# A change to a kernel

A Trainium2 kernel in raw Bass. Each change is traced through the code before it is run; then its result is given, and at the end why.

## The inputs

From the reference program:

~~~python
D_MODEL = 1024
BATCH = 1
SEQ = 512
DEPTH = 1
CHUNK = 64
N_META = 16
Q_BLOCK = 128
EPS = 1e-6
NEG_INF = -1e30
ROPE_BASE = 10000.0
FOX_HEADS = 8
FOX_HEAD_DIM = D_MODEL // (2 * FOX_HEADS)
FOX_WIDTH = FOX_HEADS * FOX_HEAD_DIM
MLA_HEADS = 8
MLA_NOPE_DIM = 64
MLA_ROPE_DIM = 32
MLA_V_DIM = D_MODEL // (2 * MLA_HEADS)
MLA_Q_RANK = D_MODEL // 4
MLA_KV_RANK = D_MODEL // 8
MLA_QK_DIM = MLA_NOPE_DIM + MLA_ROPE_DIM
MLA_WIDTH = MLA_HEADS * MLA_V_DIM
D_MIX = FOX_WIDTH + MLA_WIDTH
IN_SPLITS = (FOX_WIDTH, FOX_WIDTH, FOX_WIDTH, FOX_HEADS, FOX_WIDTH,
             MLA_Q_RANK, MLA_KV_RANK, MLA_ROPE_DIM, MLA_WIDTH)
D_IN = sum(IN_SPLITS)
CTX_LEN = 256
GRID_W = 64
D_MIX_2 = D_MODEL
HEAD_DIM = 64
ATT_HEADS = 8
ATT_KV_HEADS = 2
GQA_GROUP = ATT_HEADS // ATT_KV_HEADS
D_ATT = ATT_HEADS * HEAD_DIM
D_ATT_KV = ATT_KV_HEADS * HEAD_DIM
ATT_SCALE = HEAD_DIM ** -0.5
ROPE_THETA = 10000.0
ROPE_PAIRS = HEAD_DIM // 4
RWKV_HEADS = 8
RWKV_HEAD = 64
D_DECAY_LORA = 64
def setup_inputs(seed=0):
    out = dict(first_inputs(seed))
    for name, value in second_inputs(seed + 1).items():
        if name != "x":
            out[name + "_2"] = value
    return out
def setup_inputs(seed=0):
    import zlib
    import numpy as np
    out = dict(_drawn_inputs(seed))
    spreads = {}
    factors = {'q_norm': 4.3,
     'kv_norm': 2.828,
     'ctx_2': 4.161,
     'c_ctx_2': 3.316,
     'b_ada_2': 7.604,
     'q_gain_2': 8.0,
     'k_gain_2': 8.0,
     'decay_up_2': 8.0,
     'iclr_a0_2': 5.594,
     'iclr_up_2': 3.306,
     'k_k_2': 3.521,
     'k_a_2': 3.224,
     'lnx_g_2': 8.0,
     'lnx_b_2': 54.134,
     'ln1_b_2': 2.947,
     'ln2_b_2': 2.918}
    for name, (base, spread) in spreads.items():
        noise = np.random.default_rng([zlib.crc32(name.encode()), seed]).standard_normal(out[name].shape)
        drawn = base * np.exp(spread * noise) if base else spread * noise
        out[name] = __import__('jax').numpy.asarray(drawn.astype(out[name].dtype))
    for name, factor in factors.items():
        out[name] = (out[name] * factor).astype(out[name].dtype)
    return out
~~~

## The kernel

This version passes the check below. Parts that the changes do not touch are left out, as marked.

~~~python
from contextlib import ExitStack
import concourse.bass as bass
from concourse import mybir
F32 = mybir.dt.float32
U32 = mybir.dt.uint32
BF16 = mybir.dt.bfloat16
ALU = mybir.AluOpType
ACT = mybir.ActivationFunctionType
AX = mybir.AxisListType.X
P = 128
D = 1024
KT = D // P
# ... lines 13 to 22 left out
BANK = 512
EPS1, LN_EPS, GN_EPS, L2_EPS = 1e-6, 1e-5, 64e-5, 1e-12
ALPHA = 2.0 ** 0.25
# ... lines 26 to 30 left out
for _name, _w in (("ident", 128), ("ident2", 64), ("causal", 128), ("mcos", 80), ("msin", 80),
# ... lines 32 to 52 left out
(LOAD, FIRST, PROJ1, FOX, MLAPREP, MLA, OUT1, MOD, PROJ2, QTURN, GQA, RWKV, RWPOST, OUT2, ROUTE, EXPERTS,
 FINAL) = range(17)
N_SCAN = 27
LIVES = [
    ("kept", KEPT, LOAD, FINAL), ("const", NCONST - KEPT, LOAD, RWPOST), ("vec", NVEC, LOAD, FINAL), ("small", 624, LOAD, FINAL),
# ... lines 58 to 64 left out
    ("qrot", 3 * 512, PROJ2, QTURN),
# ... lines 66 to 70 left out
    ("mod", 96, LOAD, FINAL), ("csil", 16, LOAD, PROJ1), ("adarow", 4 * 512, LOAD, PROJ1), ("ctx", 2 * D, MLA, MOD), ("lnx", 6 * D, OUT1, MOD),
    ("hT", KT * TOK2, OUT1, PROJ2),
    ("gq", 4 * 512, OUT1, QTURN), ("gkv", 6 * 256, OUT1, GQA), ("gsq", 512, PROJ2, QTURN),
    ("gtmp", 2 * 256, PROJ2, QTURN), ("gains", 128, PROJ2, QTURN),
    ("gqT", 8 * 512, QTURN, GQA), ("gkT", TOK2, QTURN, GQA),
    ("raw", 2 * 772, PROJ2, QTURN), ("nbr", 2 * 770, PROJ2, QTURN),
    ("rT", 4 * SEQ, PROJ2, RWPOST), ("kT", 4 * TOK2, PROJ2, RWPOST), ("vT", 4 * TOK2, PROJ2, RWPOST),
    ("wal", TOK2, PROJ2, RWKV), ("gl", TOK2, PROJ2, RWPOST),
    ("mixT2", 4 * 512, GQA, OUT2),
    ("kkT", 4 * TOK2, PROJ2, RWKV), ("kksq", 4 * TOK2, PROJ2, PROJ2), ("kkn", TOK2, PROJ2, QTURN),
    ("lora", 2 * 512, GQA, RWKV), ("gateup", 512, GQA, RWPOST), ("scanc", NSCANC, GQA, RWKV),
# ... lines 82 to 88 stand in the diff
    ("aff", 64, OUT2, ROUTE), ("picked", 48, ROUTE, EXPERTS),
    ("hotT", 2 * 512, EXPERTS, EXPERTS), ("xrows", D, EXPERTS, EXPERTS),
    ("xinT", 2 * KT * P, EXPERTS, EXPERTS), ("xring", 4 * SLOT, OUT2, EXPERTS), ("xlate", SLOT, ROUTE, EXPERTS), ("xlast", SLOT, EXPERTS, EXPERTS),
    ("sg", 512 * 2, EXPERTS, EXPERTS), ("hidT", 2 * 512, EXPERTS, EXPERTS),
    ("ypair", 2 * D, EXPERTS, EXPERTS),
# ... lines 94 to 97 left out
def place():
    def order(t):
        return t[0] != "xring", t[0] not in ("kept", "vec", "small", "mod"), first.index(t[0]) if t[0] in first else 99, -(t[3] - t[2]), -t[1]
# ... lines 101 to 138 left out
U_UP = len(PROJ1_UNITS)
U_OUT, U_IN2, U_OUT2, U_EXP = U_UP + 2, U_UP + 4, U_UP + 10, U_UP + 12
# ... lines 141 to 144 left out
JOBS += [(PROJ2, "gkv", _i, "a") for _i in range(6)]
JOBS += [(PROJ2, "gq", _i, "a") for _i in range(4)]
JOBS += [(PROJ2, "rw", _i, "a") for _i in range(11)] + [(PROJ2, "kksum", 0, "a")]
JOBS += [(PROJ2, "rw", _i, "a") for _i in range(11, 14)]
# ... lines 149 to 157 left out
XSLOTS = ((U_OUT2 - 2) % RING, (U_OUT2 - 1) % RING, 4, 5, 6, 7, U_OUT2 % RING, (U_OUT2 + 1) % RING, 8, 9)
XN = len(XSLOTS)
SCAN_SLOT = (U_OUT2 - 1) % RING
# ... lines 161 to 177 left out
    for kind, e, n in EXP_ORDER:
# ... lines 179 to 183 left out
STAGES = {
    "dve_stage": (
        "small_clear x4_var x0_var x1_var x2_var x3_var mvar_ready flog_ready cq_scaled hs0_var hs1_var ys0_var hs2_var ys1_var hs3_var "
        "ys2_var hs4_var ys3_var hs5_var gvar_ready kkn_ready "
        "yc0 yc1 yvar0 yn0 yvar1 yn1 boosted0 boosted1 yc2 yc3 yvar2 yn2 yvar3 yn3 boosted2 boosted3 z0_var folds_summed f0_var z1_var f1_var z2_var f2_var z3_var f3_var logits_in aff_ready rank_ready  "
        "o0_var o1_mean o2_var o1_var o3_mean o3_var ").split(),
# ... lines 190 to 201 stand in the diff
        ("R1b", 0), ("an", 1), ("ab", 1), ("U0", 0), ("tX0", 1), ("Z1", 1), ("T", 0), ("x1", 1),
        ("rows", 1), ("U1", 0), ("Z2", 1), ("tX1", 1), ("dS1", 0), ("dS2", 0), ("x2", 1), ("lora", 2),
        ("Z3", 1), ("tX2", 1), ("y1", 0), ("x3", 1), ("ak", 1), ("tX3", 1), ("Z4", 1), ("y2", 0),
# ... lines 205 to 211 left out
    "act": (
        ("R1", 0), ("AbT", 1), ("U", 0), ("XT0", 1), ("ArbT", 1), ("Te", 0), ("rowe", 1), ("U1e", 0),
        ("XT1", 1), ("XT2", 1), ("tsg", 2), ("ta", 2), ("XT3", 1), ("Ei", 2), ("vn", 1), ("ya", 0),
# ... lines 215 to 247 left out
def program(nc, w, out):
    at, top = place()
    with ExitStack() as ctx:
        arena = ctx.enter_context(nc.sbuf_tensor("arena", [P, top], F32))
        ring = ctx.enter_context(nc.sbuf_tensor("ring", [P, RING, SLOT], F32))
        halves = ctx.enter_context(nc.sbuf_tensor("halves", [P, NHALF], BF16))
        unit_half, causal_half, outweigh_half = halves[:, 0:128], halves[:, 128:256], halves[:, 256:320]
# ... lines 255 to 260 stand in the diff
                sems[name] = ctx.enter_context(nc.semaphore(name))
            return sems[name]
        def stage(name):
            return sem(next(k for k, v in STAGES.items() if name in v))
        def after(name):
            return stage(name), next(v.index(name) + 1 for v in STAGES.values() if name in v)
        def T(name, lo=0, n=None, p=(0, P)):
            off, size = at[name]
            assert lo + (size - lo if n is None else n) <= size, name
            return arena[p[0]:p[1], off + lo:off + (size if n is None else lo + n)]
# ... lines 271 to 281 left out
        def small(n):
            small_at[0] += n
            assert small_at[0] <= 624
            return T("small", small_at[0] - n, n)
        def bank(b, lo=0, n=BANK, p=(0, P)):
            return PS[p[0]:p[1], b * BANK + lo:b * BANK + lo + n]
        def bc(ap, n):
            return ap.unsqueeze(2).broadcast_to([ap.shape[0], ap.shape[1], n])
        def rep(ap, n):
            return ap.unsqueeze(1).broadcast_to([ap.shape[0], n, ap.shape[1]])
        def unit(i):
            _, k, n = units[i]
            if i < U_EXP:
                return ring[:, i % RING, 0:k * n].rearrange("p (k n) -> p k n", k=k)
            slot = XSLOTS[(i - U_EXP) % XN]
            where = ring[:, slot, :] if slot < RING else T("xlate") if slot == 8 else T("xlast") if slot == 9 else T("xring", (slot - RING) * SLOT, SLOT)
            return where.rearrange("p (k n) -> p k n", k=k)
        ln2 = ring[:, XSLOTS[(6 * EXP - 6) % XN], 0:2 * D]
        SUMS = (4, 6, 0, 2)
        def summed(t):
            return PS[:, SUMS[t] * BANK:(SUMS[t] + 2) * BANK]
# ... lines 303 to 305 left out
        bn_parts = small(12).rearrange("p (c n) -> p c n", n=6)
        bn_both = small(2)
        ln_var, ln_std, ln_rstd, ln_nb = (small(22) for _ in range(4))
        st_sum, st_nmean, st_ss, st_var, st_std, st_rstd, st_nb = (small(6) for _ in range(7))
        nbias, rsum, rinv = (small(32) for _ in range(3))
        gss, gstd, grs = small(44), small(44), small(44)
        mss, mstd, mrs = small(10), small(10), small(10)
        omsc = small(32)
        kah, kao = small(4), small(4)
        wcs = (small(8), small(8))
        yst, yvar, ystd = small(32), small(32), small(32)
        rmx, rsm, rri = small(4), small(4), small(4)
        lscale, unit_col = small(4), small(1)
        m8 = small(8)
        ada_sum = small(16).rearrange("p (b c) -> p b c", b=2)
        block = ctx.enter_context(nc.Block())
        phase_n = {}
        def phase_leave(e):
            e.drain()
            e.sem_inc(sem("phase_left"), 1)
            phase_n[e] = phase_n.get(e, 0) + 1
# ... lines 327 to 333 left out
            def link(ins):
                n[0] += 1
                ins.then_inc(sem(name), 1)
                e.wait_ge(sem(name), n[0])
                return ins
# ... lines 339 to 343 left out
        def unit_wait(pe, i):
            pe.wait_ge(*loaded(i))
        LAST_OF_UNIT = {U_UP: ("mq", 3), U_UP + 1: ("mk", 3), U_IN2: ("gkv", 5), U_IN2 + 1: ("gq", 3),
                        U_IN2 + 2: ("rw", 3), U_IN2 + 3: ("rw", 7), U_IN2 + 4: ("rw", 11), U_IN2 + 5: ("rw", 13)}
        def last_read(i):
# ... lines 349 to 356 left out
            if U_OUT2 <= i < U_EXP:
# ... lines 358 to 363 left out
        def _(sp):
# ... lines 365 to 369 left out
            for i, (src, k, n) in enumerate(units[:U_EXP]):
# ... lines 371 to 377 left out
                if i == UNIT_OF["cqkv"]:
                    sp.dma_start(unit(i)[:, :, 416:424], w["w_in"][0][:, 1536:1544].rearrange("(k p) n -> p k n", p=P))\
                        .then_inc(sem("flog_loaded"), 16)
                sp.dma_start(unit(i)[:, :, 0:416] if i == UNIT_OF["cqkv"] else unit(i), src).then_inc(loaded(i)[0], 16)
            for x, (src, _, _) in enumerate(units[U_EXP:]):
# ... lines 383 to 385 left out
                elif slot == SCAN_SLOT:
# ... lines 387 to 389 left out
                    sp.dma_start(T("ln1"), w["ln1"].broadcast_to([P, 2 * D])).then_inc(sem("ln1_loaded"), 16)
# ... lines 391 to 400 left out
                else:
                    for i, t in enumerate(TILES):
                        sp.wait_ge(sem("xn_ready"), i + 1)
                        sp.dma_start(xn_dram[t * P:(t + 1) * P, :], T("xn", t * D, D)).then_inc(sem("xn_saved"), 16)
                    sp.wait_ge(sem("phase_left"), 4 * 8)
                    sp.wait_ge(sem("rows_in"), 16)
                sp.dma_start(unit(U_EXP + x), src).then_inc(loaded(U_EXP + x)[0], 16)
            sp.wait_ge(sem("down_half"), EXP - 1)
            sp.dma_start(ln2, w["ln2"].broadcast_to([P, 2 * D])).then_inc(sem("ln2_loaded"), 16)
# ... lines 410 to 450 left out
        def att_scores(kind, qt, r):
            lo = 2 * r * BANK + (128 if kind == "gqa" else 248 if qt == 3 else 0)
            return PS[:, lo:lo + att_width(kind, qt)]
        def tails(G):
            return sum(1 for g in range(G + 1) if g >= 2 * PAIRS or g % PAIRS >= 12)
        def att_pe(pe, kind):
            for i in range(PAIRS + 2):
# ... lines 458 to 479 left out
                if 1 <= i < PAIRS + 1:
                    G, qt = BASE[kind] + i - 1, (i - 1) // 4
                    nk = att_chunks(kind, qt)
                    for r in range(2):
# ... lines 484 to 488 left out
                        for c in range(nk):
                            to = bank(4 + r, c * P, P) if c < 4 else bank(6, r * 256 + (c - 4) * P, P)
                            mm = pe.transpose(to, probs[kind][:, G % 2, r, c * P:c * P + P], C("ident"))
                        mm.then_inc(sem("probs_turned"), 1)
                if i >= 2:
# ... lines 494 to 512 left out
                    mm = pe.transpose(bank(7, P, P), scaled[:, G % 2, :], C("ident"))
                    mm.then_inc(sem("pair_done"), 1)
        def att_act(act, kind):
            for i in range(PAIRS + 3):
                if i >= 3:
# ... lines 518 to 521 left out
                    act.activation(factor[:, G % 2, :], bank(7, P, P), ACT.Copy).then_inc(sem("factor_out"), 1)
# ... lines 523 to 532 left out
                if 1 <= i < PAIRS + 1:
# ... lines 534 to 538 left out
                    if nk > 4:
                        n = (nk - 4) * P
                        act.activation(probTs[kind][:, G % 2, :, 512:512 + n],
                                       bank(6).rearrange("p (r n) -> p r n", r=2)[:, :, 0:n], ACT.Copy)\
                            .then_inc(sem("tails_out"), 1)
                    else:
                        act.activation(probTs[kind][:, G % 2, 1, 0:nk * P], bank(5, 0, nk * P), ACT.Copy)\
# ... lines 546 to 692 left out
        def jobs_pe(pe, phase, before=None):
            for n, (ph, name, i, _) in enumerate(JOBS):
                if ph != phase:
                    continue
                if (name, i) in FIRST_OF_UNIT:
                    unit_wait(pe, FIRST_OF_UNIT[(name, i)])
# ... lines 699 to 797 left out
        def jobs_empty(e, which, phase, after=None, behind=None):
# ... lines 799 to 814 left out
        ident = C("ident")
# ... lines 816 to 819 left out
        mod = T("mod").rearrange("p (c v) -> p c v", v=2)
# ... lines 821 to 827 left out
        xn = T("xn").rearrange("p (t d) -> p t d", d=D)
# ... lines 829 to 859 left out
        def pcol(b, d, half=0):
            return (2 * b + d) * BANK + half * 256
        def pair(b, half=0):
            return PS[:, 2 * b * BANK:(2 * b + 2) * BANK].rearrange("p (d n) -> p d n", d=2)[:, :, half * 256:
                                                                                            half * 256 + 256]
        def pair4(b, half=0):
            return PS[:, 2 * b * BANK:(2 * b + 2) * BANK].rearrange("p (d s n) -> p d s n", d=2, n=64)[
                :, :, half * 4:half * 4 + 4, :]
        def pair_wide(b, part):
            return PS[:, 2 * b * BANK:(2 * b + 2) * BANK].rearrange("p (d s n) -> p d s n", d=2, n=128)[
# ... lines 870 to 874 left out
        def masks(name, i=0):
            return C(name, i * 256, 256).rearrange("p (s n) -> p s n", n=64).unsqueeze(1).broadcast_to([P, 2, 4, 64])
# ... lines 877 to 881 left out
        def needs(e, *ops):
            for op, c in ops:
                name, n = SCAN_COUNT.get((op, c), (None, 0))
                if n > waited.get((e, name), 0):
                    e.wait_ge(sem(name), n)
                    waited[e, name] = n
# ... lines 888 to 898 left out
        def rep2(ap, n):
            return ap.unsqueeze(1).broadcast_to([ap.shape[0], n, ap.shape[1], ap.shape[2]])
# ... lines 901 to 915 left out
        def over_head(x, i):
            return per_head(x, i).unsqueeze(3).broadcast_to([P, 4, 2, 64])
        def by_pair(b):
            return bank(b).rearrange("p (j m) -> p j m", j=4)
        def rwkv_pe(pe, mixed):
# ... lines 921 to 940 left out
            def split(x, where, width=64, part=0):
                def block(d, j, q):
                    i, o = half_other(where, j, q)
                    lo = (4 * o + 2 * d + j // 2) * width + part * 64
                    return x[i * 64:i * 64 + 64, lo:lo + 64]
                return block
# ... lines 947 to 950 left out
            def product(b, half, frm, to, lhs, rhs, clear="each", by_direction=False):
                begun = set()
                for j, q, d in heads(frm, to):
# ... lines 954 to 956 left out
                    mm = pe.matmul(PS[i * 64:i * 64 + 64, lo:lo + 64], lhs(d, j, q), rhs(d, j, q),
# ... lines 958 to 961 left out
            def opened_by_unit():
                for q in range(2):
                    lo = pcol(2, q, 0)
                    pe.matmul(PS[:, lo:lo + 256], unit_half, rep(outweigh_half, 4), start=True, stop=True,
                              skip_group_check=True)
            def turned(b, half, src, opens=True):
                for d in range(2):
                    for j2 in range(2):
                        lo = pcol(b, d, half) + j2 * P
                        mm = pe.matmul(PS[:, lo:lo + P], src(d, j2), ident, is_transpose=True, start=(opens and j2 == 0), stop=True,
# ... lines 972 to 977 left out
            def two_products(b, lhs, g):
                n = 2 if g >= 4 else 1
                for j, q, d in heads(A, B):
                    i, o = half_other(B, j, q)
                    lo = (2 * b + o) * BANK + (2 * d + j // 2) * 128
                    mm = pe.matmul(PS[i * 64:i * 64 + 64, lo:lo + 64 * n], whole(W[lhs], A)(d, j, q),
# ... lines 984 to 1018 left out
            for g in range(-2, 12):
                now, near, ahead = g, g + 1, g + 2
                if runs("R1b", now):
                    needs(pe, ("R1a", now), ("al", now), ("Smul", now - 1))
                    signal(product(1, 0, A, A, al_of(now), split(W[f"S{now % 2}"], A), clear="no"), "R1b", now)
# ... lines 1024 to 1034 left out
                if runs("U0", now):
                    needs(pe, ("R1", now), ("XTf", now))
                    signal(product(1, 1, A, B, whole(W["XTf"], A), split(W["R1"], A), clear="bank"), "U0", now)
# ... lines 1038 to 1040 left out
                if runs("tX0", near):
                    needs(pe, ("X0", near), ("vn", near - 1))
# ... lines 1043 to 1046 left out
                if runs("T", now):
                    needs(pe, ("U", now), ("Nf", now), ("XT0", near))
                    signal(product(3, 1, B, A, whole(W["Nf"], B), split(W["U"], B)), "T", now)
# ... lines 1050 to 1053 left out
                if runs("x1", near):
                    needs(pe, ("Zm1", near), ("XT0", near))
                    signal(product(2, 0, A, B, whole(W["XT"], A), split(W["Z"], A)), "x1", near)
# ... lines 1057 to 1059 left out
                    signal(turned(0, 1, pairs_of(W["kd"])), "rows", near)
                if runs("U1", now):
                    needs(pe, ("Te", now))
                    signal(product(1, 1, A, B, whole(W["XTf"], A), split(W["T"], A), clear="no"), "U1", now)
# ... lines 1064 to 1074 stand in the diff
                if runs("tX1", near):
                    needs(pe, ("xa1", near), ("XT0", near))
                    signal(turned(3, 0, pairs_of(W["X"])), "tX1", near)
                if runs("dS1", now):
                    needs(pe, ("rowe", now), ("vn", now), ("U1e", now))
                    signal(product(1, 0, B, A, row_op(now, 1), whole(W["vN"], B), clear="bank"), "dS1", now)
                if runs("dS2", now):
                    needs(pe, ("U1e", now))
                    signal(product(1, 0, B, A, row_op(now, 0), split(W["U"], B), clear="no"), "dS2", now)
                if runs("x2", near):
                    needs(pe, ("Zm2", near), ("XT1", near))
                    signal(product(2, 0, A, B, whole(W["XT"], A), split(W["Z"], A)), "x2", near)
# ... lines 1087 to 1095 left out
                if runs("y1", now):
                    needs(pe, ("rt", now), ("U1e", now), ("Sadd", now), ("Smul", now - 1))
                    signal(product(1, 1, A, A, rt_of(now), split(W[f"S{now % 2}"], A), clear="bank"), "y1", now)
                if runs("x3", near):
                    needs(pe, ("Zm3", near), ("XT2", near))
                    signal(product(2, 0, A, B, whole(W["XT"], A), split(W["Z"], A)), "x3", near)
# ... lines 1102 to 1110 left out
                if runs("y2", now):
                    needs(pe, ("y1", now), ("Ark", now), ("vn", now))
                    signal(product(1, 1, B, A, split(W[f"ArkT{now % 2}"], B), whole(W["vN"], B), clear="no"), "y2", now)
# ... lines 1114 to 1116 left out
                if runs("y3", now):
                    needs(pe, ("ArbM", now), ("U1e", now))
                    signal(product(1, 1, B, A, split(W[f"ArbT{now % 2}"], B), split(W["U"], B), clear="no"), "y3", now)
                if runs("xt4", near):
                    needs(pe, ("Zm4", near), ("XT3", near))
                    signal(product(2, 0, A, A, split(W["Z"], A), whole(W["XT"], A), by_direction=True), "xt4", near)
                if runs("R1a", near):
                    needs(pe, ("Aak", near), ("vn", near), ("Sadd", near - 1), ("ya", near - 1), ("yd", near - 1))
# ... lines 1125 to 1134 stand in the diff
            pe.wait_ge(sem("rw_out"), 2)
            gate(2)
            pe.wait_ge(sem("yn_affine"), 1)
# ... lines 1138 to 1147 left out
        def experts_pe(pe):
            def gather(p):
                pe.wait_ge(sem("rows_in"), 16 * (p + 1))
                for half in range(2):
                    if p >= 1:
                        pe.wait_ge(sem("xin_dve" if half else "xin_act"), p)
                    for k in range(4):
                        f = (4 * half + k) * P
                        mm = pe.transpose(bank(4 + half, k * P, P), T("xrows", f, P), ident)
# ... lines 1157 to 1165 left out
            def gate_up(e, n, u, c):
# ... lines 1167 to 1172 left out
                for k in range(4):
                    x = xinT[:, e // 2 % 2, 4 * n + k, e % 2 * CAP:e % 2 * CAP + CAP]
                    pe.matmul(bank(c, 0, 512, (0, 64)), x, unit(u)[:, k, c * 512:c * 512 + 512],
                              start=(n == 0 and k == 0), stop=(n == 1 and k == 3))
                    mm = pe.matmul(bank(c, 0, 512, (64, 128)), x, unit(u + 1)[:, k, c * 512:c * 512 + 512],
# ... lines 1178 to 1182 left out
            def down(e, u):
                unit_wait(pe, u)
# ... lines 1185 to 1188 left out
                for f in range(8):
                    if f == 4:
                        unit_wait(pe, u + 1)
                    rows = unit(u + f // 4)[:, f % 4, :]
# ... lines 1193 to 1210 left out
            def rows_to_sum(t, n):
                pe.matmul(bank(SUMS[t] + n), ident, x2[:, t, n * 512:n * 512 + 512], start=True, stop=False)
# ... lines 1213 to 1228 left out
            for e in range(EXP + 1):
                if e < EXP:
                    unit_wait(pe, u)
                    unit_wait(pe, u + 1)
# ... lines 1233 to 1248 left out
                if e < EXP:
                    unit_wait(pe, u)
                    unit_wait(pe, u + 1)
# ... lines 1252 to 1263 left out
                dve.tensor_tensor_scan(W["P"][:, 0:256], C("seg", 0, 256), W["sg"][:, 0:256], 0.0, ALU.mult, ALU.add)
                return dve.tensor_tensor_scan(W["P"][:, 256:512][:, ::-1], C("seg", 256, 256)[:, ::-1],
                                              W["sg"][:, 256:512][:, ::-1], 0.0, ALU.mult, ALU.add)
# ... lines 1267 to 1410 left out
        def _(pe):
# ... lines 1412 to 1456 left out
            for t in range(4):
# ... lines 1458 to 1460 left out
                for n in range(2):
                    if t == 0:
                        unit_wait(pe, U_OUT + n)
# ... lines 1464 to 1519 left out
            def turn_u(i):
                t = TILES[i]
                pe.wait_ge(sem("u_ready"), i + 1)
                for k in range(KT):
                    mm = pe.transpose(bank(2 * t + k // 4, k % 4 * P, P), xn[:, t, k * P:k * P + P], ident)
# ... lines 1525 to 1533 left out
            def folds():
                pe.wait_ge(sem("u_left"), 2)
                pe.wait_ge(*after("folds_summed"))
                pe.matmul(bank(2 * TILES[0] + 1, 0, 48), unit_col.broadcast_to([P, P]), T("foldsum"), start=True, stop=True)\
                    .then_inc(stage("lconst_rep"), 1)
# ... lines 1539 to 1554 left out
            for t in range(4):
                at = 64 * (t // 2)
                mm = pe.matmul(bank(2 * TILES[2], t % 2 * P, P, (at, at + EXP)), aff[:, t, :], ident, start=True, stop=True)
            mm.then_inc(stage("aff_turned"), 1)
            for c in range(8):
                mm = pe.matmul(bank(2 * TILES[1] + c // 4, (c % 4) * P, P), mod[:, 40 + c, 0:1].broadcast_to([P, P]), ident,
                               start=True, stop=True)
            mm.then_inc(stage("gt2_rep"), 1)
            pe.wait_ge(*after("rank_ready"))
            for half, (tok, val) in enumerate(((top_tok, top_val), (top_tok, top_other))):
                rows = slice(64 * half, 64 * half + EXP)
                for q in range(2):
                    which = ident[rows, 64 * half + q:64 * half + EXP:2]
# ... lines 1568 to 1570 left out
            mm.then_inc(stage("rank_turned"), 1)
# ... lines 1572 to 1574 left out
        def _(act):
# ... lines 1576 to 1578 left out
            def xT_half(t, A):
                act.wait_ge(sem("x_turned"), t + 2)
                for k in range(4):
                    ins = act.activation(xT[:, k, META + t * P:META + t * P + P], bank(A, k * P, P), ACT.Copy,
# ... lines 1583 to 1624 left out
            for h in range(H):
                act.activation(mkT[64:96, h, :], T("krT", 0, 528, (0, 32)), ACT.Copy)
            jobs_empty(act, "a", MLAPREP)
            act.wait_ge(sem("slot_act"), sum(j[3] == "a" for j in JOBS if j[0] <= MLAPREP))
            for h in range(0, H, 2):
                act.wait_ge(sem("q_turned"), h + 1)
                act.activation(mqT[0:QK, h, :], bank(q_bank(h), 0, 512, (0, QK)), ACT.Copy, scale=MLA_SCALE)
# ... lines 1632 to 1636 left out
            def hT_half(i):
                act.wait_ge(sem("h_turned"), i + 1)
                v, A = (1, 6 - 2 * i) if i < 2 else (0, 2 * i - 4)
                for k in range(4):
                    ins = act.activation(hT[:, k, i * P:i * P + P], bank(A, k * P, P), ACT.Identity,
                                         scale=omsc[:, 8 * v + k:8 * v + k + 1], bias=mod[:, k, v:v + 1])
# ... lines 1643 to 1645 left out
            for t in range(4):
                act.wait_ge(sem("y_done"), t + 1)
                act.activation(T("junk"), PS[:, t * 1024:t * 1024 + 1024], ACT.Square, accum_out=st_ss[:, t:t + 1])\
# ... lines 1649 to 1667 left out
            jobs_empty(act, "a", PROJ2, last_hT)
            for t in range(6):
# ... lines 1670 to 1672 left out
                for gg in range(2):
                    ins = act.activation(gkD[half:half + 64, gg, t % 3 * P:t % 3 * P + P],
                                         bank(b, 0, P, (gg * 64, gg * 64 + 64)), ACT.Copy)
                if t >= 2:
                    for lo in (0, 64):
                        ins = act.activation(gqT[lo:lo + 64, 0:4, (t - 2) * P:(t - 1) * P],
                                             bank(2 + b, 0, 512, (0, 64)).rearrange("p (j t) -> p j t", j=4),
                                             ACT.Copy, scale=GQA_SCALE)
# ... lines 1681 to 1687 left out
            def first_y(g):
                for d in range(2):
                    y = yacc[:, :, (step_tok(g, d) - CTX) // 64, :].rearrange("p (s o) n -> p o s n", o=2)
                    ins = act.activation(y, pair4(1, 1)[:, :, 2 * d:2 * d + 2, :], ACT.Copy)
# ... lines 1692 to 1707 left out
            for g in range(-2, 12):
                now, near, ahead = g, g + 1, g + 2
                if runs("R1", now):
                    needs(act, ("R1b", now), ("U0", now - 1))
                    signal(act.activation(both("R1"), pair(1, 0), ACT.Copy), "R1", now)
                if now == 11:
                    root_y(1)
                if runs("AbT", near):
                    needs(act, ("ab", near), ("Z4", near - 1), ("Nf", near - 1))
                    signal(act.activation(W["AbT"].rearrange("p (s q n) -> p q s n", q=2, n=64), pair_wide(0, 0), ACT.Copy), "AbT", near)
                if runs("U", now):
                    needs(act, ("U0", now), ("dS2", now - 1), ("y3", now - 1))
                    signal(act.activation(both("U"), pair(1, 1), ACT.Copy), "U", now)
                if runs("XT0", near):
                    needs(act, ("tX0", near), ("XTf", near - 1))
                    signal(act.activation(both("XT"), pair(3, 0), ACT.Copy), "XT0", near)
                if runs("ArbT", near):
                    needs(act, ("ab", near), ("y3", near - 2))
                    signal(act.activation(both4(f"ArbT{near % 2}"), pair_wide(0, 1), ACT.Copy), "ArbT", near)
                if runs("Te", now):
                    needs(act, ("T", now))
                    signal(act.activation(both("T"), pair(3, 1), ACT.Copy), "Te", now)
                if runs("rowe", near):
                    needs(act, ("rows", near), ("dS2", near - 2))
                    for d in range(2):
                        ins = act.activation(bkN[near % 2][:, d], bank(d).rearrange("p (a m) -> p a m", a=2), ACT.Copy)
                    signal(ins, "rowe", near)
                if runs("U1e", now):
                    needs(act, ("U1", now))
                    signal(act.activation(both("U"), pair(1, 1), ACT.Copy), "U1e", now)
# ... lines 1738 to 1740 left out
                if runs("XT1", near):
                    needs(act, ("tX1", near), ("x1", near))
                    signal(act.activation(both("XT"), pair(3, 0), ACT.Copy), "XT1", near)
                if runs("XT2", near):
                    needs(act, ("tX2", near), ("x2", near))
                    signal(act.activation(both("XT"), pair(3, 0), ACT.Copy), "XT2", near)
# ... lines 1747 to 1754 left out
                if runs("XT3", near):
                    needs(act, ("tX3", near), ("x3", near))
                    signal(act.activation(both("XT"), pair(3, 0), ACT.Copy), "XT3", near)
# ... lines 1758 to 1762 left out
                if runs("vn", near):
                    needs(act, ("vnT", near), ("R1a", near - 1), ("dS1", near - 1), ("y2", near - 1))
                    signal(act.activation(both("vN"), pair(3, 0), ACT.Copy), "vn", near)
# ... lines 1766 to 1773 left out
                if runs("kf", ahead):
                    needs(act, ("ta", ahead), ("ak", ahead - 1), ("rows", ahead - 1))
                    for j in range(4):
                        ins = act.activation(both4("kd")[:, :, j, :], both4("a")[:, :, j, :], ACT.Identity, scale=kah[:, j:j + 1],
                                             bias=kao[:, j:j + 1])
# ... lines 1779 to 1786 stand in the diff
            root_y(3)
            affine(2)
            affine(3)
            phase_end(act)
            def u_out(i):
                if i >= 2:
                    act.wait_ge(sem("logits_of"), i - 1)
                for half in range(2):
                    act.wait_ge(sem("u_turned"), 2 * i + half + 1)
                    act.activation(h2T[:, i % 2, 4 * half:4 * half + 4, :], bank(2 * TILES[i] + half).rearrange("p (k t) -> p k t", k=4),
                                   ACT.Copy).then_inc(sem("u_left"), 1)
            def normed_rows(i):
# ... lines 1799 to 1801 left out
                act.activation(xn[:, t, :].rearrange("p (k m) -> p m k", k=KT), x2[:, t, :].rearrange("p (m k) -> p m k", k=KT),
                               ACT.Identity, scale=ln_rstd[:, 10 + i:11 + i], bias=ln_nb[:, 10 + i:11 + i])\
                    .then_inc(sem("xn_ready"), 1)
            for t in range(4):
# ... lines 1806 to 1808 left out
                if t == 2:
                    act.wait_ge(*after("lconst_rep"))
                    act.activation(T("lconst"), bank(2 * TILES[0] + 1, 0, 48), ACT.Copy).then_inc(stage("lconst_ready"), 1)
# ... lines 1812 to 1815 left out
            act.dma_start(T("tokrow"), w["tokrow"].broadcast_to([P, SEQ])).then_inc(sem("late_rows_loaded"), 16)
            act.wait_ge(*after("logits_in"))
            act.activation(T("aff"), T("aff"), ACT.Exp).then_inc(stage("aff_exp"), 1)
            normed_rows(3)
            act.wait_ge(*after("gt2_rep"))
            act.activation(T("grow2"), PS[:, 2 * TILES[1] * BANK:(2 * TILES[1] + 2) * BANK], ACT.Copy).then_inc(stage("gt2_ready"), 1)
            phase_end(act)
            def xin_half(p):
                act.wait_ge(sem("gathered"), 2 * p + 1)
                for k in range(4):
                    ins = act.activation(xinT[:, p % 2, k, :], bank(4, k * P, P), ACT.Identity,
                                         scale=omsc[:, 16 + k:17 + k], bias=mod[:, 24 + k, 0:1])
                ins.then_inc(sem("xin_act"), 1)
            xin_half(0)
            for e in range(EXP + 1):
                if e:
# ... lines 1832 to 1834 left out
                    act.activation(T("hidT", ((e - 1) % 2) * 512, 512), bank(2), ACT.Copy)\
# ... lines 1836 to 1846 left out
            def row_sum(t):
                act.wait_ge(sem("scattered"), 4 * EXP - 8 + 2 * t + 2)
                act.activation(x2[:, t, :], summed(t), ACT.Copy, accum_out=ln_rstd[:, 18 + t:19 + t])\
# ... lines 1850 to 1863 left out
        def _(dve):
            link = chain(dve, "dve_chain")
            dve.memset(T("small"), 1.0).then_inc(stage("small_clear"), 1)
# ... lines 1867 to 1916 left out
            def ada_rows(name, i):
# ... lines 1918 to 1920 left out
                u = unit(UNIT_AT[("ada", a)])
# ... lines 1922 to 1978 left out
            dve.tensor_scalar(omsc[:, 0:8], mod[:, 8:16, 0], 1.0, None, ALU.add)
            dve.tensor_scalar(omsc[:, 8:16], mod[:, 8:16, 1], 1.0, None, ALU.add)
            dve.tensor_scalar(omsc[:, 16:24], mod[:, 32:40, 0], 1.0, None, ALU.add)
            phase_end(dve)
            tmp_rope = [T("rtmp")]
            def rope_q(name, i):
# ... lines 1985 to 1988 left out
                c, s = rep(qcos[:, i, :], 8), rep(qsin[:, i, :], 8)
# ... lines 1990 to 1999 left out
            def hT_half(i):
                dve.wait_ge(sem("h_turned"), i + 1)
                v, A = (1, 6 - 2 * i) if i < 2 else (0, 2 * i - 4)
                for k in range(4, KT):
                    ins = dve.tensor_scalar(hT[:, k, i * P:i * P + P], bank(A + 1, (k - 4) * P, P),
                                            omsc[:, 8 * v + k:8 * v + k + 1], mod[:, k, v:v + 1], ALU.mult, ALU.add)
# ... lines 2006 to 2017 left out
            for t in range(4):
# ... lines 2019 to 2023 left out
                link(dve.scalar_tensor_tensor(out=ytmp[:, t % 2, :], in0=PS[:, t * 1024:t * 1024 + 1024],
# ... lines 2025 to 2049 left out
            def head_tile(t):
                k = gkv[:, t, 0:128].rearrange("p (h n) -> p h n", n=64)
                link(dve.tensor_tensor(k, k, bc(grs[:, 32 + 2 * t:34 + 2 * t], 64), ALU.mult))
                ins = dve.tensor_tensor(k, k, rep(T("gains", 64, 64), 2), ALU.mult)
# ... lines 2054 to 2058 left out
                c, s = rep2(acos[:, t - 2], 2), rep2(asin[:, t - 2], 2)
# ... lines 2060 to 2063 left out
                link(dve.tensor_tensor(q, q, rep(T("gains", 0, 64), 8), ALU.mult))
                for gg in range(2):
# ... lines 2066 to 2068 left out
                    c, s = rep2(acos[:, t - 2], 4), rep2(asin[:, t - 2], 4)
# ... lines 2070 to 2114 left out
            def normed_keys(j):
                dve.wait_ge(sem("kk_spread"), j + 1)
                A = (4 + 2 * (j % 2)) * BANK
                dve.tensor_tensor(kkT[:, j, :], kkT[:, j, :], PS[:, A:A + TOK2], ALU.mult).then_inc(sem("kk_ready"), 1)
# ... lines 2119 to 2144 left out
                                              op0=ALU.mult, op1=ALU.add))
            def logits_out(i):
                dve.wait_ge(sem("logits_of"), i + 1)
# ... lines 2148 to 2160 stand in the diff
                        logit_base(j)
                    logits_out(0)
                c = slice(6 + i, 7 + i)
# ... lines 2164 to 2167 left out
                u = xn[:, t, :].rearrange("p (k m) -> p m k", k=KT)
# ... lines 2169 to 2191 left out
            dve.wait_ge(*after("aff_exp"))
# ... lines 2193 to 2195 left out
            dve.wait_ge(*after("aff_turned"))
# ... lines 2197 to 2214 left out
            dve.wait_ge(*after("rank_turned"))
# ... lines 2216 to 2226 left out
            def place_slots(p):
# ... lines 2228 to 2231 left out
                dve.tensor_scalar(hotT[:, p % 2, :], T("tokrow"), slot_tok[:, p:p + 1], slot_gate[:, p:p + 1],
                                  ALU.is_equal, ALU.mult).then_inc(sem("hotT_ready"), 1)
            def xin_half(p):
                dve.wait_ge(sem("gathered"), 2 * p + 2)
                for k in range(4, 8):
                    ins = dve.tensor_scalar(xinT[:, p % 2, k, :], bank(5, (k - 4) * P, P), omsc[:, 16 + k:17 + k],
                                            mod[:, 24 + k, 0:1], ALU.mult, ALU.add)
                ins.then_inc(sem("xin_dve"), 1)
            def y_out(e):
# ... lines 2241 to 2245 left out
                for n in range(2):
                    g2 = T("grow2", n * 512, 512, (lo, lo + 64))
# ... lines 2248 to 2322 left out
        def _(pool):
# ... lines 2324 to 2328 left out
            pool.tensor_copy(unit_half, C("ident")).then_inc(sem("halves_made"), 1)
# ... lines 2330 to 2347 left out
            pool.dma_start(mqT[QK:QK + 4, :, :], rep(w["chunk_rows"][:, 0:SEQ], 8)).then_inc(sem("side_rows"), 16)
            pool.dma_start(mkT[QK:QK + 4, :, :], rep(w["chunk_rows"][:, SEQ:2 * SEQ + META], 8))\
                .then_inc(sem("side_rows"), 16)
            pool.memset(T("mprob"), 0.0)
            pool.wait_ge(sem("side_rows"), 48)
            phase_end(pool)
            pool.dma_start(T("xres").rearrange("p (t d) -> p t d", d=D), w["x"][0].rearrange("(t p) d -> p t d", p=P))\
# ... lines 2355 to 2360 stand in the diff
            pool.wait_ge(sem("ctx_loaded"), 16)
            phase_end(pool)
            pool.wait_ge(sem("hT_ready"), 6)
            pool.wait_ge(sem("hT_act"), 6)
# ... lines 2365 to 2370 stand in the diff
                if i >= 2:
                    pool.wait_ge(sem("shifted"), i - 1)
# ... lines 2373 to 2378 stand in the diff
            pool.dma_start(lora[64:128], w["iclr_up_2"][0].rearrange("d k n -> k d n")).then_inc(sem("lora_loaded"), 16)
            pool.dma_start(T("scanc"), w["consts"][:, NCONST:NCONST + NSCANC]).then_inc(sem("lora_loaded"), 16)
            pool.dma_start(T("gateup"), w["gate_up_2"][0]).then_inc(sem("gate_loaded"), 16)
            pool.wait_ge(sem("lora_loaded"), 48)
# ... lines 2383 to 2437 left out
            pool.tensor_tensor(folded[:, 0], by_expert, rep(omsc[:, 16:24], EXP), ALU.mult).then_inc(sem("router_folded"), 1)
            pool.tensor_tensor(folded[:, 2], by_expert, rep(mod[:, 24:32, 0], EXP), ALU.mult).then_inc(sem("router_folded"), 1)
            pool.wait_ge(sem("router_folded"), 2)
            pool.tensor_tensor(folded[:, 1], folded[:, 0], rep(T("lncol"), EXP), ALU.mult).then_inc(sem("router_folded"), 1)
            for i, t in enumerate(TILES):
                pool.wait_ge(sem("xn_ready"), i + 1)
                pool.tensor_scalar(x2[:, t, :], x2[:, t, :], ALPHA, None, ALU.mult)
# ... lines 2445 to 2452 left out
def constants():
# ... lines 2454 to 2457 left out
    c["ident"][:] = p == n128
# ... lines 2459 to 2478 left out
        before = (s < o) if d == 0 else (s > o)
# ... lines 2480 to 2532 left out
def kernel(**inputs):
# ... lines 2534 to 2543 left out
    arrays["tokrow"] = np.arange(SEQ, dtype=np.float32)[None, :]
    arrays["gains"] = np.concatenate([inputs["q_gain_2"], inputs["k_gain_2"]], 1)
    w = {n: nc.dram_tensor(n, a.shape, mybir.dt.from_np(a.dtype), kind="ExternalInput").ap()
         for n, a in arrays.items()}
    out = nc.dram_tensor("out", (1, SEQ, D), F32, kind="ExternalOutput").ap()
# ... lines 2549 to 2551 left out
~~~

## The check

Each version is built for the chip and then run in the instruction-level simulator with its race detector on. The run must end, and the outputs must be finite and agree with the reference within bounds. A version can fail by a data race, a semaphore race, a deadlock, NaN or inf, wrong values, a read of memory that it has not written, or a refusal by the build. The simulator fills memory that was never written with NaN and refuses most reads of bytes that still belong to an earlier tile.

## Change 1, to the kernel above

~~~diff
--- before.py
+++ after.py
@@ -82,7 +82,7 @@
     ("yacc", 4 * 512, RWKV, RWPOST), ("scan", N_SCAN * 512, RWKV, RWPOST), ("rwT", 4 * 512, RWKV, OUT2),
 ] + [
     ("x2", 4 * D, RWPOST, FINAL), ("ln1", 2 * D, RWPOST, ROUTE),
-    ("grow", D, RWPOST, ROUTE), ("tokrow", 512, ROUTE, EXPERTS), ("grow2", D, OUT2, EXPERTS),
+    ("gaterow", D, PROJ2, PROJ2), ("tokrow", 512, ROUTE, EXPERTS), ("grow2", D, OUT2, EXPERTS),
     ("xn", 4 * D, OUT2, ROUTE), ("h2T", 2 * D, OUT2, ROUTE), ("router", 128, RWPOST, ROUTE),
     ("lncol", 8, RWPOST, ROUTE), ("folded", 3 * 128, OUT2, ROUTE), ("foldsum", 48, OUT2, ROUTE), ("lconst", 48, OUT2, ROUTE),
     ("lbase", 64, OUT2, ROUTE),
@@ -190,12 +190,12 @@
     "act_stage": (
         "x4_ss x4_std x0_ss x0_std x1_ss x1_std x2_ss x2_std x3_ss x3_std mss_ready mstd_ready logf_ready hs0_std hs1_std ys0_ss ys0_std hs2_std ys1_ss ys1_std "
         "hs3_std ys2_ss ys2_std hs4_std ys3_ss ys3_std hs5_std gstd_ready "
-        "ysq0 ysq1 ystd0 ystd1 gt1_ready ysq2 ysq3 ystd2 ystd3 z0_std f0_std z1_std f1_std lconst_ready z2_std f2_std z3_std f3_std aff_exp gt2_ready  "
+        "ysq0 ysq1 ystd0 ystd1 ysq2 ysq3 ystd2 ystd3 z0_std f0_std z1_std f1_std lconst_ready z2_std f2_std z3_std f3_std aff_exp gt2_ready  "
         "o1_sum o0_std o1_ss o3_sum o2_std o1_std o3_ss o3_std ").split(),
     "pool_stage": (
         "rk0 rk1 rk2 rk3 ").split(),
     "pe_stage": (
-        "bonus0 bonus1 gt1_rep bonus2 bonus3 lconst_rep aff_turned gt2_rep rank_turned ").split(),
+        "bonus0 bonus1 bonus2 bonus3 lconst_rep aff_turned gt2_rep rank_turned ").split(),
 }
 SCAN_STEP = {
     "pe": (
@@ -255,6 +255,7 @@
         PS = ctx.enter_context(nc.psum_tensor("PS", [P, 8 * BANK], F32))
         x1_dram = nc.dram_tensor("x1_scratch", (P, 4 * D), F32, kind="Internal").ap()
         xn_dram = nc.dram_tensor("xn_scratch", (SEQ, D), F32, kind="Internal").ap()
+        gate_dram = nc.dram_tensor("gate_scratch", (1, D), F32, kind="Internal").ap()
         sems = {}
         def sem(name):
             if name not in sems:
@@ -1064,11 +1065,6 @@
                 if now == 11:
                     pe.wait_ge(*after("boosted1"))
                     turn_y(1)
-                    needs(pe, ("vn", 11))
-                    for c in range(8):
-                        mm = pe.matmul(bank(6 + c // 4, (c % 4) * P, P), mod[:, 16 + c, 0:1].broadcast_to([P, P]), ident,
-                                       start=True, stop=True)
-                    mm.then_inc(stage("gt1_rep"), 1)
                 if runs("Z2", near):
                     needs(pe, ("xa1", near))
                     signal(product(2, 0, B, A, whole(W["AbT"], B), whole(W["X"], B)), "Z2", near)
@@ -1125,10 +1121,9 @@
                     signal(product(1, 0, B, A, split(W["AakT"], B), whole(W["vN"], B), clear="bank"), "R1a", near)
             needs(pe, ("ya", 7), ("yd", 11))
             pe.wait_ge(sem("rw_out"), 1)
-            for n in range(2):
-                unit_wait(pe, U_OUT2 + n)
+            pe.wait_ge(sem("weights_gated"), 4)
             mixed(0, 0)
-            pe.wait_ge(*after("gt1_ready"))
+            needs(pe, ("vn", 11))
             bonus(2)
             bonus(3)
             mixed(0, 1, range(4))
@@ -1779,8 +1774,6 @@
                     signal(ins, "kf", ahead)
             for name, n in SCAN_TOTAL.items():
                 act.wait_ge(sem(name), n)
-            act.wait_ge(*after("gt1_rep"))
-            act.activation(T("grow"), PS[:, 6 * BANK:8 * BANK], ACT.Copy).then_inc(stage("gt1_ready"), 1)
             squared(2)
             squared(3)
             root_y(2)
@@ -2148,13 +2141,12 @@
                 link(dve.scalar_tensor_tensor(out=aff[:, TILES[i], :], in0=bank(2 * TILES[i], 0, EXP),
                                               scalar=lscale[:, i:i + 1], in1=T("lbase", 16 * i, 16), op0=ALU.mult, op1=ALU.add))
             dve.wait_ge(sem("x1_back"), 16)
-            dve.wait_ge(*after("gt1_ready"))
             dve.wait_ge(sem("ln1_loaded"), 48)
             for i, t in enumerate(TILES):
                 x = x2[:, t, :]
                 dve.wait_ge(sem("y_done"), 4 + i + 1)
-                link(dve.tensor_tensor(xn[:, t, :], PS[:, t * 1024:t * 1024 + 1024], T("grow"), ALU.mult))
-                link(dve.scalar_tensor_tensor(out=x, in0=x, scalar=ALPHA, in1=xn[:, t, :], op0=ALU.mult, op1=ALU.add))
+                link(dve.scalar_tensor_tensor(out=x, in0=x, scalar=ALPHA, in1=PS[:, t * 1024:t * 1024 + 1024],
+                                              op0=ALU.mult, op1=ALU.add))
                 if i == 3:
                     dve.wait_ge(*after("lconst_ready"))
                     for j in range(3):
@@ -2355,6 +2347,7 @@
                 .then_inc(sem("xres_loaded"), 16)
             pool.dma_start(T("norm_post"), w["norm_post"].broadcast_to([P, D])).then_inc(sem("npost_loaded"), 16)
             pool.dma_start(ctxr, w["ctx_2"][0].rearrange("(t p) d -> p t d", p=P)).then_inc(sem("ctx_loaded"), 16)
+            pool.dma_start(gate_dram[0, :].rearrange("(c p) -> p c", p=P), mod[:, 16:24, 0]).then_inc(sem("gate_saved"), 16)
             att_pool(pool, "mla", mgate)
             pool.wait_ge(sem("xres_loaded"), 16)
             pool.wait_ge(sem("npost_loaded"), 16)
@@ -2365,6 +2358,8 @@
             pool.wait_ge(sem("x1_saved"), 64)
             pool.dma_start(T("gains"), w["gains"].broadcast_to([P, 128])).then_inc(sem("gains_loaded"), 16)
             pool.memset(T("raw"), 0.0).then_inc(sem("raw_clear"), 1)
+            pool.wait_ge(sem("gate_saved"), 16)
+            pool.dma_start(T("gaterow"), gate_dram.broadcast_to([P, D])).then_inc(sem("gate_rows"), 16)
             for i in range(14):
                 lo = 258 if (i < 4 or i == 13) else 0
                 pool.wait_ge(sem("raw_ready"), i + 1)
@@ -2373,6 +2368,13 @@
                 r = raw[:, i % 2, :]
                 pool.tensor_tensor(nbr[:, i % 2, lo:770], r[:, lo:770], r[:, lo + 2:772], ALU.add)\
                     .then_inc(sem("nbr_ready"), 1)
+                if 9 <= i < 13:
+                    n, k = (i - 9) // 2, (i - 9) % 2 * 4
+                    pool.wait_ge(sem("gate_rows"), 16)
+                    unit_wait(pool, U_OUT2 + n)
+                    weights = unit(U_OUT2 + n)[:, k:k + 4, :]
+                    pool.tensor_tensor(weights, weights, rep(T("gaterow", n * 512, 512), 4), ALU.mult)\
+                        .then_inc(sem("weights_gated"), 1)
             pool.wait_ge(sem("gains_loaded"), 16)
             phase_end(pool)
             pool.dma_start(lora[0:64], w["decay_up_2"][0].rearrange("d k n -> k d n")).then_inc(sem("lora_loaded"), 16)
~~~

### Trace

1. Hunks in order.
- LIVES: `grow` (D, RWPOST to ROUTE) goes; `gaterow` (D, PROJ2 to PROJ2) comes.
- STAGES: `gt1_ready` leaves the act list and `gt1_rep` leaves the pe list.
- New DRAM scratch `gate_dram` (1, D).
- PE scan, `now == 11`: eight matmuls into banks 6 and 7 go, with `needs(("vn", 11))`.
- PE tail: two `unit_wait` become `weights_gated` >= 4; the `gt1_ready` wait becomes `needs(pe, ("vn", 11))`.
- ACT: the `gt1_rep` wait and the copy of banks 6-7 into `grow` go.
- DVE: the `gt1_ready` wait goes; two ops per tile become one `scalar_tensor_tensor` reading PSUM.
- Pool: DMA of `mod[:, 16:24, 0]` to DRAM, semaphore `gate_saved`.
- Pool: broadcast DMA into `gaterow`, semaphore `gate_rows`.
- Pool: at i = 9..12 in-place multiplies on units U_OUT2 and U_OUT2+1, semaphore `weights_gated`.

2. Algebra. The old product was y[:, d] * grow[:, d], then x*ALPHA plus that. Since y = mix @ W, scaling column d of W by gate[d] gives the same y up to fp32 rounding. The old `grow`: stationary `mod[:, 16+c, 0:1]` broadcast against `ident` gives out[:, c*128+m] = mod[m, 16+c, 0]. The new path: `gate_dram[0, :].rearrange("(c p) -> p c", p=P)` puts partition p, column c at c*128+p. For c=0, p=5 both give index 5; for c=7, p=127 both give 1023. The values match.

3. Is `mod` complete when the save is issued? DVE computes `omsc` from `mod[:, 8:16]` and `mod[:, 32:40]` and then runs `phase_end(dve)`, ahead of the rope work. The ada units lie in the first projection, and `adarow` and `csil` end at PROJ1. Pool issues the save after its `phase_end` following `side_rows`, so after MLAPREP. `mod` lives to FINAL, so it is not reused. The writes of columns 16:24 are among left-out lines, but the printed phase structure puts them earlier.

4. Is the save legal? Shapes are [128, 8] on both sides, F32 to F32, issued from Pool, partitions from dim 0. The inner steps are 2 elements in SBUF and 128 in DRAM, so 1024 runs of 4 bytes. The Trainium skill's DMA page says a non-contiguous last dim lowers to one descriptor per element: slow, not illegal. The count per engine is about 64, far from any stated limit.

5. DRAM read after write: `pool.wait_ge(sem("gate_saved"), 16)` stands before the broadcast DMA. One DMA increments `gate_saved` by 16, so only its full completion meets the wait. `gate_rows` also has one producer, and each multiply follows `wait_ge(sem("gate_rows"), 16)`. Closed by those two waits.

6. When may `gaterow` be written? It starts at PROJ2 and may lie over tiles that end at MOD, such as `ctx` or `lnx`. Pool has waited for `hT_ready` 6, `hT_act` 6 and `x1_saved` 64. All six hT tiles exist, so the PE has read the normed rows and x1 has gone to DRAM. `raw`, also from PROJ2, is memset at the same point. These waits close it for the printed tiles.

7. When is U_OUT2 in the ring? `XSLOTS` sends slots 4..7 to the four slots of `xring`, so RING is 4. U_OUT2 = U_UP+10 takes the slot of U_UP+6 = U_IN2+2, last read by ("rw", 3). U_OUT2+1 takes the slot of U_IN2+3, last read by ("rw", 7). Pool trips:
- i=9: n=0, k=0, waits for U_OUT2.
- i=10: n=0, k=4.
- i=11: n=1, k=0, waits for U_OUT2+1.
- i=12: n=1, k=4.
At i=9 `raw_ready` is at least 10, so job rw 3 is long past. At i=11 `raw_ready` is at least 12, so rw 7 is past. The loads in front on SP, U_IN2+4 and U_IN2+5, need gkv 5 and gq 3, also past. No cycle: the loads do not depend on `nbr_ready` of the same trip, which is issued before the multiply.

8. Do the multiplies cover the weights once each? `unit()` gives [P, 8, 512]; slices 0:4 and 4:8 for both n give four disjoint blocks. `rep(T("gaterow", n*512, 512), 4)` is [P, 4, 512], matching. If n is the column half, as in the OUT1 loop `for n in range(2): ... unit_wait(pe, U_OUT + n)` and `bank(SUMS[t] + n)`, the factors match the columns. Pool touches SBUF only. The output is exactly the first input, so each element is read before it is written.

9. The PE now waits for `weights_gated` >= 4. Four increments exist, on one engine, and each multiply waited for its load. Thus the removed `unit_wait`s are implied. The semaphore has no other target. The ring slots are next used by expert loads, behind the output reads of the same PE stream.

10. Removed `gt1_ready` also carried ACT's `for name, n in SCAN_TOTAL.items()` waits to the PE. Does `bonus(2)` lose something? Banks 6 and 7 are `pair(3, ...)`; their last ACT reads are `Te` 11 and `vn` 11. `U1` 11 waited for `Te` 11, and `needs(pe, ("vn", 11))` is stated again (y2 at step 11 already had it). Banks 2 and 3 are covered by `("ya", 7), ("yd", 11)`. The body and banks of `bonus` are left out; the old gate matmuls wrote banks 6 and 7 behind the same `vn` condition. No printed reader of those banks remains unwaited.

11. Stage counts: `after` computes indices from the lists. With gt1_rep gone, bonus2 becomes increment 3 on the PE, and exactly one increment is removed. ACT is the same: ysq2 moves from 6 to 5. Both match the deleted `then_inc`s.

12. DVE: `in0=x` in SBUF, `in1=PS[...]` in PSUM, one PSUM tensor input, which the Trainium skill's PSUM page permits. The span of two banks was read before by the multiply. `y_done` 4+i+1 guards it, and the `link` wait holds the following op. x2 is guarded by `x1_back` 16. The old first write of `xn` here is unneeded, since u is written to `xn` later in the loop.

13. Lifetime end of `gaterow`. Pool has no `phase_end` between the trip loop and the `lora` loads, and `raw` and `nbr` live to QTURN, while `gaterow` ends at PROJ2. Could `gqT` or `gkT`, starting at QTURN, lie on it and be written by ACT during the multiply of i=12? ACT's `gqT` write needs PE transposes of tiles that DVE finished. If DVE ran its 14 shift trips first, `nbr_ready` 14 comes from Pool's i=13, behind the i=12 multiply. The DVE order and the placement are in left-out lines. The suspicion stays possible, not shown: it needs both an overlap in the arena and DVE turning heads before its last shift.

14. Space: `gaterow` adds 4 KiB at PROJ2 and `grow` frees 4 KiB from RWPOST to ROUTE. The PROJ2 total cannot be formed.

15. Weighing: values, counts, ring loads and operands close. The riskiest new access is the Pool in-place multiply on the out weights, closed by `unit_wait(pool, U_OUT2 + n)` before and `weights_gated` 4 after. The one remaining fault would be a data race on `gaterow` at the PROJ2/QTURN seam, which the printed lines do not establish. The forecast is a pass.

Verdict before the run: it passes the check (chance of passing: 68 in 100).

### Result

The version was refused by the build.

~~~text
ValueError: Your last dimension for gate_scratch ap.ap=[[1, 128], [128, 8]] isn't contiguous! This results in O(n) DMAs for 1 element each. Fix or silence with `dma_start(..., allow_slow_non_contiguous=True)` or `with nc.allow_non_contiguous_dma(reason=...)`, which add [1, 1] padding
  line 2551, in kernel: program(nc, w, out)
  line 2314, in program: @block.gpsimd
  line 2350, in _: pool.dma_start(gate_dram[0, :].rearrange("(c p) -> p c", p=P), mod[:, 16:24, 0]).then_inc(sem("gate_saved"), 16)
~~~

## Trying a fix

The build refuses Pool's save into `gate_scratch` at line 2350. The added `rearrange("(c p) -> p c", p=P)` gives `[[1, 128], [128, 8]]`: 128 partitions at step 1, then 8 elements at step 128, so no two elements of the last dimension are neighbours. The source `mod[:, 16:24, 0]` has the same slip: `mod` is split by `v=2`, so its inner step is 2. A repair must make both sides contiguous and keep the broadcast read contiguous. Pool can pack the eight columns into the start of `gaterow`, save them in order (p c), and read the row back whole. Column c*128+m of the weights then needs row element m*8+c, which a strided view of `gaterow` in the multiply supplies. Transposing on the DRAM read instead would only repeat the fault there.

~~~diff
--- before.py
+++ after.py
@@ -1122,5 +1122,5 @@
             needs(pe, ("ya", 7), ("yd", 11))
             pe.wait_ge(sem("rw_out"), 1)
-            pe.wait_ge(sem("weights_gated"), 4)
+            pe.wait_ge(sem("weights_gated"), 5)
             mixed(0, 0)
             needs(pe, ("vn", 11))
@@ -2348,5 +2348,4 @@
             pool.dma_start(T("norm_post"), w["norm_post"].broadcast_to([P, D])).then_inc(sem("npost_loaded"), 16)
             pool.dma_start(ctxr, w["ctx_2"][0].rearrange("(t p) d -> p t d", p=P)).then_inc(sem("ctx_loaded"), 16)
-            pool.dma_start(gate_dram[0, :].rearrange("(c p) -> p c", p=P), mod[:, 16:24, 0]).then_inc(sem("gate_saved"), 16)
             att_pool(pool, "mla", mgate)
             pool.wait_ge(sem("xres_loaded"), 16)
@@ -2359,4 +2358,7 @@
             pool.dma_start(T("gains"), w["gains"].broadcast_to([P, 128])).then_inc(sem("gains_loaded"), 16)
             pool.memset(T("raw"), 0.0).then_inc(sem("raw_clear"), 1)
+            pool.tensor_copy(T("gaterow", 0, 8), mod[:, 16:24, 0]).then_inc(sem("weights_gated"), 1)
+            pool.wait_ge(sem("weights_gated"), 1)
+            pool.dma_start(gate_dram[0, :].rearrange("(p c) -> p c", c=8), T("gaterow", 0, 8)).then_inc(sem("gate_saved"), 16)
             pool.wait_ge(sem("gate_saved"), 16)
             pool.dma_start(T("gaterow"), gate_dram.broadcast_to([P, D])).then_inc(sem("gate_rows"), 16)
@@ -2373,6 +2375,7 @@
                     pool.wait_ge(sem("gate_rows"), 16)
                     unit_wait(pool, U_OUT2 + n)
-                    weights = unit(U_OUT2 + n)[:, k:k + 4, :]
-                    pool.tensor_tensor(weights, weights, rep(T("gaterow", n * 512, 512), 4), ALU.mult)\
+                    weights = unit(U_OUT2 + n)[:, k:k + 4, :].rearrange("p k (c m) -> p k c m", m=P)
+                    gates = T("gaterow").rearrange("p (m c) -> p c m", c=8)[:, 4 * n:4 * n + 4, :]
+                    pool.tensor_tensor(weights, weights, rep2(gates, 4), ALU.mult)\
                         .then_inc(sem("weights_gated"), 1)
             pool.wait_ge(sem("gains_loaded"), 16)
~~~

Both sides of the save now end in eight neighbouring elements, and the broadcast reads a contiguous row. The strided view restores gate[c*128+m]. The packing copy shares `weights_gated`, so the PE's target becomes 5: one copy and four multiplies. No space or semaphore is added, and the copy, save and broadcast are ordered by waits. What weighs against it is what the refusal hid: the life of `gaterow` at its two ends, and left-out lines around the ring. Chance of passing: 66 in 100.

The patched version failed with a data race.

~~~text
RaceCondition: Single-core race (core 0)
WRITE(arena) without proper synchronization with prior op READ(arena) which is Pool instruction #76, but this WRITE is only synchronized with Pool instructions through #73.
Prior Instruction I-14088 :  PL TensorTensor wait:S[unit_loaded1]>=128 out=[dt.float32@ring_set+6144:[[16384, 128], [1, 2048]]] in=[dt.float32@ring_set+6144:[[16384, 128], [1, 2048]], dt.float32@arena_set+8222:[[40184, 128], [0, 4], [1, 4], [8, 128]]] op=AluOpType.mult  update:S[weights_gated]++1
Current Instruction I-10053 : ACT Activation wait:S[qk_turned]>=1 out=[dt.float32@arena_set+8218:[[40184, 64], [1, 128]]] in=[dt.float32@PS_set:[[4096, 64], [1, 128]], 0, 1, 0] func=ActivationFunctionType.Copy 
~~~

### A second try, on top of the first

The refusal is gone: both DMAs now build, and the fault it hid shows, the seam that step 13 suspected. Pool #76 reads `gaterow` at 8222 (base 8218, n=1) and multiplies ring words 6144 to 8191, slot 1 with k=4, so it is trip i=12. ACT's Copy on `qk_turned` >= 1 writes arena words 8218 to 8345, which fits the `gkD` copy at t=0, in a tile that starts at QTURN. `gaterow` ends at PROJ2, but ACT is ordered only behind Pool #73, likely the `nbr` add of trip 11. The life was declared shorter than the reads. ACT must wait for `weights_gated` 5, the copy and all four multiplies, before its first turned tile. Extending the life to QTURN would serve too, but it moves tiles in a tight arena.

~~~diff
--- before.py
+++ after.py
@@ -1662,4 +1662,5 @@
                     act.activation(gstd, gss, ACT.Sqrt).then_inc(stage("gstd_ready"), 1)
             jobs_empty(act, "a", PROJ2, last_hT)
+            act.wait_ge(sem("weights_gated"), 5)
             for t in range(6):
                 act.wait_ge(sem("qk_turned"), t + 1)
~~~

ACT's QTURN copies now follow the last read of `gaterow`, and no address moves. Trip 12 needs `raw_ready` 13, likely from ACT's jobs already emptied, `shifted` 11, and the load of U_OUT2+1, whose slot was freed by rw 7. A deadlock would need DVE to wait for a later ACT copy before its eleventh shift, which is unlikely. A DVE write into another QTURN tile over `gaterow`, in left-out lines, is the larger remaining risk. Chance of passing: 66 in 100.

The patched version passed the check.

The run confirms that the packed save builds and that the reported race is gone; the patched version was not run on a chip. The patch cures the fault: all reads of `gaterow` now precede ACT's `t` loop. It gives up the overlap of those ACT copies with Pool's last multiply. That `gkD` lies in "a tile that starts at QTURN" is a guess, since its tile is left out. A longer `LIVES` entry for `gaterow` is another place to mend. The first try says that a repair must make both sides contiguous. That is too strict: the message also offers `allow_slow_non_contiguous=True`, which was not tried.

## Why change 1 failed

The refusal follows from the builder's rule, as its message puts it: in a raw Bass kernel like this one, a last dimension of a DMA that steps over elements, as this one does, must be made contiguous unless a flag silences it. The Trainium skill's DMA page gives the cost behind it, one descriptor per element. Before the change no row was saved: PE and ACT made `grow` through PSUM.

The second rule is that a tile whose declared life ends at a phase may share its bytes with tiles of the next, so every write there must be ordered after its last read. Before the change no Pool gate read stood at that seam.

On a chip. The build refuses this version, so no program exists and nothing reaches a chip.

The trace in hindsight. Step 4 went wrong. It found the deciding facts, "the inner steps are 2 elements in SBUF and 128 in DRAM, so 1024 runs of 4 bytes", and closed them with "slow, not illegal". That took a performance rule as proof that the builder accepts the pattern. The printed DMAs would have raised the doubt: `w["x"][0].rearrange("(t p) d -> p t d", p=P)`, the `ctx_2` load and the `w_in` load with `"(k p) n -> p k n"` all keep a contiguous innermost dimension, and the `lora` loads keep `n` last.

Step 13 raised a second suspicion, and the first try's run bore it out: once the save built, the checker reported a race at that seam. The step left it as "possible, not shown" and tied it to DVE turning heads before its last shift. The report shows an overlap in the arena and ACT ordered only behind Pool #73. That fits DVE turning heads before its last shifts, though the DVE order itself is in left-out lines. Step 13 is wrong where it says that Pool has no `phase_end` between the trip loop and the `lora` loads: the diff prints `phase_end(pool)` there. It stands after the last trip, and the report shows that ACT's copy does not wait for it. The patched version supplies that order with one wait on `weights_gated`.

Step 15 put the riskiest access at the in-place multiply, past the line that was refused, and named the seam as the one remaining fault, which rested on step 4. Step 11 also miscounts, without effect on the outcome: in the full act list `ysq2` moves from place 34 to 33, and 6 to 5 holds only when counting from `ysq0`.

To carry over. When a change adds a DMA through a rearranged view, write out the [step, count] pairs of both sides; in raw Bass a last dimension with a step above 1 and several elements is refused by this builder unless it is explicitly allowed, so one descriptor per element is not merely a cost. When it adds a tile, also check that its first write follows the last use of the earlier tiles on its bytes, and that every engine that writes a later tile on those bytes is ordered after the last read of the new one.
